# A change to a kernel

A Trainium2 kernel in Tile. Each change is traced through the code before it is run; then its result is given, and at the end why.

## The inputs

From the reference program:

~~~python
D_MODEL = 1024
BATCH = 1
SEQ = 1024
DEPTH = 1
D_INNER = 2 * D_MODEL
D_ATTN = D_INNER // 2
D_SSM = D_INNER - D_ATTN
SB_HEAD_DIM = 64
SB_HEADS = D_ATTN // SB_HEAD_DIM
SSM_HEAD_DIM = 64
SSM_HEADS = D_SSM // SSM_HEAD_DIM
SSM_GROUPS = 2
SSM_STATE = 128
CONV_WIDTH = 4
SSD_CHUNK = 128
Q_BLOCK = 128
NORM_EPS = 1e-6
D_XBC = D_SSM + 2 * SSM_GROUPS * SSM_STATE
D_PROJ = 4 * D_ATTN + D_XBC + SSM_HEADS + D_SSM
DT_MIN = 1e-3
DT_MAX = 1e-1
kernel_name = "hybrid_stickbreak_ssd_layer"
_drawn_inputs = setup_inputs
def setup_inputs(seed: int = 0) -> dict:
    key = jax.random.key(seed)
    ks = jax.random.split(key, 16)
    f = jnp.float32
    nrm = jax.random.normal
    x = nrm(ks[0], (BATCH, SEQ, D_MODEL), f)
    c = nrm(ks[1], (BATCH, D_MODEL), f)
    w_ada = nrm(ks[2], (DEPTH, D_MODEL, 3 * D_MODEL), f) * D_MODEL ** -0.5
    b_ada = 0.02 * nrm(ks[3], (DEPTH, 3 * D_MODEL), f)
    norm_in_gain = 1.0 + 0.1 * nrm(ks[4], (DEPTH, D_MODEL), f)
    w_in = nrm(ks[5], (DEPTH, D_MODEL, D_PROJ), f) * D_MODEL ** -0.5
    conv_w = nrm(ks[6], (DEPTH, CONV_WIDTH, D_XBC), f) * CONV_WIDTH ** -0.5
    conv_b = 0.02 * nrm(ks[7], (DEPTH, D_XBC), f)
    dt0 = jnp.exp(jax.random.uniform(ks[8], (DEPTH, SSM_HEADS), f, math.log(DT_MIN), math.log(DT_MAX)))
    dt_bias = dt0 + jnp.log(-jnp.expm1(-dt0))
    a_log = jnp.log(jax.random.uniform(ks[9], (DEPTH, SSM_HEADS), f, 1.0, 16.0))
    d_skip = 1.0 + 0.1 * nrm(ks[10], (DEPTH, SSM_HEADS), f)
    sb_norm_gain = 1.0 + 0.1 * nrm(ks[11], (DEPTH, D_ATTN), f)
    ssm_norm_gain = 1.0 + 0.1 * nrm(ks[12], (DEPTH, D_SSM), f)
    w_out = nrm(ks[13], (DEPTH, D_INNER, D_MODEL), f) * D_INNER ** -0.5
    norm_f_gain = 1.0 + 0.1 * nrm(ks[14], (D_MODEL,), f)
    return {"x": x, "c": c, "w_ada": w_ada, "b_ada": b_ada, "norm_in_gain": norm_in_gain,
            "w_in": w_in, "conv_w": conv_w, "conv_b": conv_b, "dt_bias": dt_bias,
            "a_log": a_log, "d_skip": d_skip, "sb_norm_gain": sb_norm_gain,
            "ssm_norm_gain": ssm_norm_gain, "w_out": w_out, "norm_f_gain": norm_f_gain}
def setup_inputs(seed=0):
    import zlib
    import numpy as np
    out = dict(_drawn_inputs(seed))
    spreads = {}
    factors = {'conv_b': 7.982, 'd_skip': 4.35}
    for name, (base, spread) in spreads.items():
        noise = np.random.default_rng([zlib.crc32(name.encode()), seed]).standard_normal(out[name].shape)
        drawn = base * np.exp(spread * noise) if base else spread * noise
        out[name] = jnp.asarray(drawn.astype(out[name].dtype))
    for name, factor in factors.items():
        out[name] = (out[name] * factor).astype(out[name].dtype)
    return out
~~~

## The kernel

This version passes the check below.

~~~python
from contextlib import ExitStack
import concourse.bass as bass
import concourse.tile as tile
from concourse import mybir
from concourse.masks import make_identity
from concourse._compat import with_exitstack
F32 = mybir.dt.float32
F32R = mybir.dt.float32r
AF = mybir.ActivationFunctionType
ALU = mybir.AluOpType
AX = mybir.AxisListType
P = 128
S = 1024
D = 1024
KT = 8
TB = 8
HALF = 512
DP = 6672
EPS = 1e-6
C_Q, C_K, C_V, C_Z, C_XBC, C_DT, C_ZS = 0, 1024, 2048, 3072, 4096, 5632, 5648
@with_exitstack
def hybrid_layer_kernel(
    ctx: ExitStack,
    tc: tile.TileContext,
    x: bass.AP,
    c: bass.AP,
    w_ada: bass.AP,
    b_ada: bass.AP,
    norm_in_gain: bass.AP,
    w_in: bass.AP,
    conv_w: bass.AP,
    conv_b: bass.AP,
    dt_bias: bass.AP,
    a_log: bass.AP,
    d_skip: bass.AP,
    sb_norm_gain: bass.AP,
    ssm_norm_gain: bass.AP,
    w_out: bass.AP,
    norm_f_gain: bass.AP,
    out: bass.AP,
):
    nc = tc.nc
    V, A, G, T, SP = nc.vector, nc.scalar, nc.gpsimd, nc.tensor, nc.sync
    cp = ctx.enter_context(tc.tile_pool(name="cp", bufs=1))
    hp = ctx.enter_context(tc.tile_pool(name="hp", bufs=1))
    wp = ctx.enter_context(tc.tile_pool(name="wp", bufs=2))
    sp = ctx.enter_context(tc.tile_pool(name="sp", bufs=2))
    dr = ctx.enter_context(tc.tile_pool(name="dr", bufs=1, space=bass.MemoryType.DRAM))
    pj = ctx.enter_context(tc.tile_pool(name="pj", bufs=3, space=bass.MemoryType.PSUM))
    pz = ctx.enter_context(tc.tile_pool(name="pz", bufs=2, space=bass.MemoryType.PSUM))
    pt = ctx.enter_context(tc.tile_pool(name="pt", bufs=2, space=bass.MemoryType.PSUM))
    pv = ctx.enter_context(tc.tile_pool(name="pv", bufs=1, space=bass.MemoryType.PSUM))
    uid = [0]
    def mk(pool, tag, shape, dtype=F32, bufs=None):
        uid[0] += 1
        kw = {} if bufs is None else {"bufs": bufs}
        return pool.tile(shape, dtype, tag=tag, name=f"{tag}_{uid[0]}", **kw)
    def const(name, shape, dtype=F32):
        return cp.tile(shape, dtype, tag=name, name=name)
    def big(dtype=F32):
        return mk(sp, "big", [P, S], dtype, bufs=8)
    def bank(pool, tag):
        return mk(pool, tag, [P, HALF])
    rows = mk(sp, "cbm", [P, 2, P], bufs=2)[:, 0, :]
    SP.dma_start(rows[0:8, :], c.rearrange("o (k p) -> (o k) p", p=P))
    SP.dma_start(rows[8:24, :], b_ada[:, 0:2048].rearrange("o (k p) -> (o k) p", p=P))
    SP.dma_start(rows[24:32, :], norm_in_gain.rearrange("o (k p) -> (o k) p", p=P))
    ident = const("ident", [P, P])
    make_identity(nc, ident)
    ones = const("ones", [P, P])
    G.memset(ones, 1.0)
    eps_t = const("eps_t", [P, 2])
    G.memset(eps_t[:, 0:1], EPS)
    G.memset(eps_t[:, 1:2], 4.0 * EPS)
    pr = bank(pv, "pv")
    T.transpose(pr[:, :32], rows[0:32, :], ident[0:32, 0:32])
    cols = const("cols", [P, P])
    V.tensor_copy(cols[:, 0:32], pr[:, :32])
    cact = const("cact", [P, 8])
    A.activation(cact, cols[:, 0:8], AF.Tanh, scale=0.5)
    V.scalar_tensor_tensor(cact, cact, 1.0, cols[:, 0:8], op0=ALU.add, op1=ALU.mult)
    V.tensor_scalar_mul(cact, cact, 0.5)
    def late_consts():
        tri = const("tri", [P, P])
        G.affine_select(out=tri, in_=ones, compare_op=ALU.is_ge, fill=0.0, base=0,
                        pattern=[[1, P]], channel_multiplier=-1)
        tmp4 = mk(sp, "st", [P, 4, P], bufs=2)
        trigt = tmp4[:, 0, :]
        G.affine_select(out=trigt, in_=ones, compare_op=ALU.is_gt, fill=0.0, base=0,
                        pattern=[[-1, P]], channel_multiplier=1)
        rowb = tmp4[:, 1, :]
        G.dma_start(rowb[0:48, :], conv_w.rearrange("o t (k p) -> (o t k) p", p=P))
        G.dma_start(rowb[48:60, :], conv_b.rearrange("o (k p) -> (o k) p", p=P))
        G.dma_start(rowb[60:68, :], sb_norm_gain.rearrange("o (k p) -> (o k) p", p=P))
        G.dma_start(rowb[68:76, :], ssm_norm_gain.rearrange("o (k p) -> (o k) p", p=P))
        dsk = const("dsk", [8, 2])
        G.dma_start(dsk, d_skip.rearrange("o (k e) -> (o k) e", e=2))
        dtb = const("dtb", [P, 16])
        G.dma_start(dtb, dt_bias.broadcast_to([P, 16]))
        alog = const("alog", [P, 16])
        G.dma_start(alog, a_log.broadcast_to([P, 16]))
        dsk_rows = tmp4[0:8, 2, :]
        V.tensor_copy(dsk_rows.rearrange("k (e r) -> k e r", e=2),
                      dsk.unsqueeze(2).broadcast_to([8, 2, 64]))
        pr = bank(pv, "pv")
        T.transpose(pr[:, :76], rowb[0:76, :], ident[0:76, 0:76])
        V.tensor_copy(cols[:, 32:108], pr[:, :76])
        pr = bank(pv, "pv")
        T.transpose(pr[:, :8], dsk_rows, ident[0:8, 0:8])
        dcol = const("dcol", [P, 8])
        V.tensor_copy(dcol, pr[:, :8])
        cw = const("cw", [P, 60])
        V.tensor_scalar_mul(cw, cols[:, 32:92], 0.5)
        aneg = const("aneg", [P, 16])
        A.activation(aneg, alog, AF.Exp)
        V.tensor_scalar_mul(aneg, aneg, -1.0)
        return tri, trigt, tmp4[:, 3, :], dtb, dcol, cw, aneg
    def run(gen):
        for _ in gen:
            pass
    def chain(*gens):
        for g_ in gens:
            yield from g_
    def weave(*parts, until_first=False):
        live = [[g_, tot, 0.0] for g_, tot in parts]
        head = live[0]
        while live if not until_first else head in live:
            it = min(live, key=lambda z: z[2] / z[1])
            try:
                it[2] += next(it[0])
            except StopIteration:
                live.remove(it)
    h_hi, h_lo = [None] * KT, [None] * KT
    def split_w(raw, hi_ap, lo_ap):
        A.copy(hi_ap, raw)
        G.tensor_tensor(lo_ap, raw, hi_ap.bitcast(F32), op=ALU.subtract)
    def wtile(dtype, tag):
        return mk(wp, tag, [P, S], dtype)
    last_w = [None]
    def load_f(col):
        raw = wtile(F32, "raw")
        last_w[0] = SP.dma_start(raw[:, :KT * P].rearrange("p (k f) -> p k f", f=P),
                                 w_in[0][:, col:col + P].rearrange("(k p) f -> p k f", p=P))
        return raw
    def split_f(raw):
        n = KT * P
        whi, wlo = wtile(F32R, "whi"), wtile(F32R, "wlo")
        split_w(raw[:, :n], whi[:, :n], wlo[:, :n])
        return whi, wlo
    def mm_f(ps, whi, wlo, k):
        ws = slice(k * P, (k + 1) * P)
        for n, (w, h) in enumerate(((whi, h_hi[k]), (whi, h_lo[k]), (wlo, h_hi[k]))):
            for b in range(2):
                T.matmul(ps[b], w[:, ws], h[:, b * HALF:(b + 1) * HALF],
                         start=(k == 0 and n == 0), stop=(k == KT - 1 and n == 2))
    def inproj_f(col, res):
        whi, wlo = split_f(load_f(col))
        ps = [bank(pj, "pj"), bank(pj, "pj")]
        for k in range(KT):
            mm_f(ps, whi, wlo, k)
            yield 1.3
        res.append(ps)
    def inproj_v(vc, with_dt, v_tiles, dt_raw):
        n = 272 if with_dt else 256
        wts = {}
        for k0, k1 in (((0, 3), (3, 6), (6, 8)) if with_dt else ((0, 4), (4, 8))):
            nk = k1 - k0
            if k0 < 6:
                raw, whi, wlo = wtile(F32, "raw"), wtile(F32R, "whi"), wtile(F32R, "wlo")
            else:
                raw, whi, wlo = big(), big(F32R), big(F32R)
            rv = raw[:, :nk * n].rearrange("p (k f) -> p k f", f=n)
            rs = slice(k0 * P, k1 * P)
            SP.dma_start(rv[:, :, :256], w_in[0][rs, C_V + vc * 256:C_V + (vc + 1) * 256]
                         .rearrange("(k p) f -> p k f", p=P))
            if with_dt:
                SP.dma_start(rv[:, :, 256:272], w_in[0][rs, C_DT:C_DT + 16]
                             .rearrange("(k p) f -> p k f", p=P))
            split_w(raw[:, :nk * n], whi[:, :nk * n], wlo[:, :nk * n])
            for k in range(k0, k1):
                wts[k] = (whi, wlo, slice((k - k0) * n, (k - k0 + 1) * n))
        for i in range(TB):
            ps = bank(pj, "pj")
            ts_ = slice(i * P, (i + 1) * P)
            for k in range(KT):
                whi, wlo, ws = wts[k]
                T.matmul(ps[:, :n], h_hi[k][:, ts_], whi[:, ws], start=(k == 0), stop=False)
                T.matmul(ps[:, :n], h_hi[k][:, ts_], wlo[:, ws], start=False, stop=False)
                T.matmul(ps[:, :n], h_lo[k][:, ts_], whi[:, ws], start=False, stop=(k == KT - 1))
            for j in range(2):
                A.copy(v_tiles[j][:, i * P:(i + 1) * P], ps[:, j * P:(j + 1) * P])
            if with_dt:
                V.tensor_tensor(dt_raw[:, i, :], ps[:, 256:272], dtb, op=ALU.add)
            yield 2.6
    def v_alloc():
        return [mk(sp, "v", [P, S], bufs=3) for _ in range(2)]
    xt = []
    ssq = const("ssq", [P, TB])
    rstd = const("rstd", [P, TB])
    for i in range(TB):
        t = big()
        SP.dma_start(t, x[0, i * P:(i + 1) * P, :])
        xt.append(t)
    def aw_tile(k, s):
        n = 2 * k + s
        if n < 8:
            tag = f"h{'hl'[s]}{7 - k}"
            return hp.tile([P, KT, P], F32, tag=tag, name=f"aw{n}")
        tag, bufs = (("bc", 4), ("v", 3), ("bc", 4), ("v", 3), ("bc", 4), ("v", 3), ("bc", 4), ("be", 3))[n - 8]
        return mk(sp, tag, [P, KT, P], bufs=bufs)
    aws = []
    first = []
    for k in range(KT):
        pair = []
        for s in range(2):
            aw = aw_tile(k, s)
            SP.dma_start(aw, w_ada[0][:, s * D + k * P:s * D + (k + 1) * P]
                         .rearrange("(k p) f -> p k f", p=P))
            pair.append(aw)
        aws.append(pair)
        if k < 2:
            first.append(load_f(C_XBC + (10 if k == 0 else 8) * P))
    for i in range(TB):
        junk = mk(sp, "om", [P, 1028], bufs=2)
        A.activation(junk[:, :S], xt[i], AF.Square, accum_out=ssq[:, i:i + 1])
        A.activation(rstd[:, i:i + 1], ssq[:, i:i + 1], AF.Sqrt, scale=1.0 / D, bias=eps_t[:, 0:1])
        V.reciprocal(rstd[:, i:i + 1], rstd[:, i:i + 1])
        V.tensor_scalar_mul(xt[i], xt[i], rstd[:, i:i + 1])
    shc = const("shc", [P, 8])
    gsc = const("gsc", [P, 8])
    for n in range(2):
        whi, wlo = mk(sp, "sq", [P, S], F32R, bufs=2), mk(sp, "be", [P, S], F32R, bufs=3)
        split_w(first[n], whi, wlo)
        first[n] = (whi, wlo)
    ps_c = [bank(pj, "pj"), bank(pj, "pj")]
    ps_b = [bank(pj, "pj"), bank(pz, "pz")]
    def modulate(k):
        pa = bank(pv, "pv")
        for kk in range(KT):
            T.matmul(pa[:, 1:2], aws[k][1][:, kk, :], cact[:, kk:kk + 1],
                     start=(kk == 0), stop=(kk == KT - 1))
        acc = mk(sp, "cd", [P, P], bufs=2)
        V.tensor_scalar_mul(acc, aws[k][0][:, 0, :], cact[:, 0:1])
        for kk in range(1, KT):
            V.scalar_tensor_tensor(acc, aws[k][0][:, kk, :], cact[:, kk:kk + 1], acc,
                                   op0=ALU.mult, op1=ALU.add)
        T.matmul(pa[:, 0:1], acc, ones[:, 0:1], start=True, stop=True)
        V.tensor_tensor(shc[:, k:k + 1], pa[:, 0:1], cols[:, 8 + k:9 + k], op=ALU.add)
        V.tensor_tensor(gsc[:, k:k + 1], pa[:, 1:2], cols[:, 16 + k:17 + k], op=ALU.add)
        V.tensor_scalar(gsc[:, k:k + 1], gsc[:, k:k + 1], 1.0, cols[:, 24 + k:25 + k],
                        op0=ALU.add, op1=ALU.mult)
        hh = hp.tile([P, S], F32R, tag=f"hh{k}", name=f"hh{k}")
        hl = hp.tile([P, S], F32R, tag=f"hl{k}", name=f"hl{k}")
        hf = mk(sp, "at", [P, S], bufs=2)
        for hb in range(2):
            ptt = bank(pt, "pt")
            for q in range(4):
                i = hb * 4 + q
                T.transpose(ptt[:, q * P:(q + 1) * P], xt[i][:, k * P:(k + 1) * P], ident)
            sl = slice(hb * HALF, (hb + 1) * HALF)
            A.activation(hf[:, sl], ptt, AF.Identity, scale=gsc[:, k:k + 1], bias=shc[:, k:k + 1])
        V.tensor_copy(hh, hf)
        V.tensor_tensor(hl[:, :HALF], hf[:, :HALF], hh[:, :HALF].bitcast(F32), op=ALU.subtract)
        G.tensor_tensor(hl[:, HALF:], hf[:, HALF:], hh[:, HALF:].bitcast(F32), op=ALU.subtract)
        h_hi[k], h_lo[k] = hh, hl
    modulate(0)
    for k in range(KT):
        if k + 1 < KT:
            modulate(k + 1)
        mm_f(ps_c, *first[0], k)
        mm_f(ps_b, *first[1], k)
    tri, trigt, acT, dtb, dcol, cw, aneg = late_consts()
    def conv_post(j, ps, dst):
        u = mk(sp, "om", [P, 1028], bufs=2)
        G.memset(u[:, 0:3], 0.0)
        for b in range(2):
            A.copy(u[:, 3 + b * HALF:3 + (b + 1) * HALF], ps[b])
        V.tensor_scalar(dst, u[:, 3:3 + S], cw[:, 36 + j:37 + j], cw[:, 48 + j:49 + j],
                        op0=ALU.mult, op1=ALU.add)
        for tap in range(2, -1, -1):
            V.scalar_tensor_tensor(dst, u[:, tap:tap + S], cw[:, 12 * tap + j:12 * tap + j + 1],
                                   dst, op0=ALU.mult, op1=ALU.add)
        th = mk(sp, "th", [P, S], bufs=1)
        A.activation(th, dst, AF.Tanh)
        V.scalar_tensor_tensor(dst, th, 1.0, dst, op0=ALU.add, op1=ALU.mult)
    def conv_tile(j, dst):
        res = []
        yield from inproj_f(C_XBC + j * P, res)
        conv_post(j, res[0], dst)
    u_d = dr.tile([KT, P, S], F32, tag="u_d", name="u_d")
    y_d = dr.tile([KT, P, S], F32, tag="y_d", name="y_d")
    sq_s = mk(sp, "sq", [P, S], bufs=2)
    xs = [None] * 8
    Cg, Bg = [None, None], [None, None]
    Cg[0] = mk(sp, "bc", [P, S], bufs=4)
    Bg[0] = mk(sp, "bc", [P, S], bufs=4)
    conv_post(10, ps_c, Cg[0])
    conv_post(8, ps_b, Bg[0])
    v_cur = v_alloc()
    tmp3 = mk(sp, "st", [P, 4, P], bufs=2)
    dt_raw = tmp3[:, 3, :].rearrange("p (i h) -> p i h", h=16)
    run(inproj_v(0, True, v_cur, dt_raw))
    def xs_tiles(js):
        for j in js:
            xs[j] = big()
            yield from conv_tile(j, xs[j])
    def bc_tiles(g):
        Cg[g] = mk(sp, "bc", [P, S], bufs=4)
        yield from conv_tile(10 + g, Cg[g])
        Bg[g] = mk(sp, "bc", [P, S], bufs=4)
        yield from conv_tile(8 + g, Bg[g])
    dt_f = dt_raw.rearrange("p i h -> p (i h)")
    ex = tmp3[:, 0, :]
    V.scalar_tensor_tensor(ex, dt_f, -1.0, dt_f, op0=ALU.mult, op1=ALU.min)
    A.activation(ex, ex, AF.Exp)
    den = tmp3[:, 1, :]
    V.tensor_scalar_add(den, ex, 2.0)
    V.reciprocal(den, den)
    V.tensor_tensor(ex, ex, den, op=ALU.mult)
    usq = den
    V.tensor_tensor(usq, ex, ex, op=ALU.mult)
    ser = tmp3[:, 2, :]
    NT = 10
    V.tensor_scalar(ser, usq, 1.0 / (2 * NT + 1), 1.0 / (2 * NT - 1), op0=ALU.mult, op1=ALU.add)
    for n in range(NT - 2, -1, -1):
        V.tensor_tensor(ser, ser, usq, op=ALU.mult)
        V.tensor_scalar_add(ser, ser, 1.0 / (2 * n + 1))
    V.tensor_tensor(ser, ser, ex, op=ALU.mult)
    dt_t = const("dt_t", [P, TB, 16])
    dt_tf = dt_t.rearrange("p i h -> p (i h)")
    V.tensor_scalar(dt_tf, dt_f, 0.0, None, op0=ALU.max)
    V.scalar_tensor_tensor(dt_tf, ser, 2.0, dt_tf, op0=ALU.mult, op1=ALU.add)
    ld = tmp3[:, 1, :].rearrange("p (i h) -> p i h", h=16)
    ldf = ld.rearrange("p i h -> p (i h)")
    V.tensor_tensor(ld, dt_t, aneg.unsqueeze(1).broadcast_to([P, TB, 16]), op=ALU.mult)
    pr = bank(pt, "pt")
    T.matmul(pr[:, 0:P], tri, ldf, start=True, stop=True)
    T.matmul(pr[:, P:2 * P], trigt, ldf, start=True, stop=True)
    T.matmul(pr[:, 2 * P:3 * P], ldf, tri, start=True, stop=True)
    acum = const("acum", [P, TB, 16])
    V.tensor_copy(acum.rearrange("p i h -> p (i h)"), pr[:, 0:P])
    dte = const("dte", [P, TB, 16])
    A.activation(dte.rearrange("p i h -> p (i h)"), pr[:, P:2 * P], AF.Exp)
    V.tensor_copy(acT, pr[:, 2 * P:3 * P])
    acT_d = dr.tile([P, P], F32, tag="acT_d", name="acT_d")
    A.dma_start(acT_d, acT)
    run(xs_tiles(range(0, 4)))
    def ssd_group(g):
        Ct, Bt = Cg[g], Bg[g]
        st = None
        hs = slice(8 * g, 8 * g + 8)
        for ch in range(TB):
            ts_ = slice(ch * P, (ch + 1) * P)
            abc = mk(sp, "be", [P, 8, P], bufs=3)
            r0 = ch * 16 + 8 * g
            A.dma_start(abc, acT_d[r0:r0 + 8, :].unsqueeze(0).broadcast_to([P, 8, P]))
            m = mk(sp, "at", [P, 8, P], bufs=2)
            for h in range(8):
                V.tensor_scalar(m[:, h, :], abc[:, h, :], acum[:, ch, 8 * g + h:8 * g + h + 1], 0.0,
                                op0=ALU.subtract, op1=ALU.min)
            A.activation(m, m, AF.Exp)
            A.activation(abc, abc, AF.Exp)
            cd = mk(sp, "cdy", [P, 8], bufs=2)
            V.tensor_copy(cd, abc[:, :, P - 1])
            pc = bank(pt, "pt")
            T.matmul(pc[:, 0:P], Bt[:, ts_], Ct[:, ts_], start=True, stop=True)
            T.transpose(pc[:, P:2 * P], Bt[:, ts_], ident)
            cbm = mk(sp, "cbm", [P, 2, P], bufs=2)
            V.tensor_tensor(cbm[:, 0, :], pc[:, 0:P], tri, op=ALU.mult)
            V.tensor_copy(cbm[:, 1, :], pc[:, P:2 * P])
            V.tensor_tensor(m, m, cbm[:, 0:1, :].broadcast_to([P, 8, P]), op=ALU.mult)
            px = bank(pt, "pt")
            for j in range(4):
                T.transpose(px[:, j * P:(j + 1) * P], xs[4 * g + j][:, ts_], ident)
            xd = mk(sp, "yo", [P, 2, 8, 64], bufs=2)
            V.tensor_tensor(xd[:, 0], px.rearrange("p (h r) -> p h r", r=64),
                            dt_t[:, ch, hs].unsqueeze(2).broadcast_to([P, 8, 64]), op=ALU.mult)
            py = bank(pz, "pz")
            if ch > 0:
                G.tensor_tensor(abc, abc, Ct[:, ts_].unsqueeze(1).broadcast_to([P, 8, P]), op=ALU.mult)
            for j in range(4):
                for e in range(2):
                    h = 2 * j + e
                    po = py[64 * e:64 * e + 64, j * P:(j + 1) * P]
                    T.matmul(po, xd[:, 0, h, :], m[:, h, :], start=True, stop=(ch == 0))
                if ch > 0:
                    for e in range(2):
                        h = 2 * j + e
                        po = py[64 * e:64 * e + 64, j * P:(j + 1) * P]
                        T.matmul(po, st[:, h, :], abc[:, h, :], start=False, stop=True)
            for j in range(4):
                jj = 4 * g + j
                V.scalar_tensor_tensor(xs[jj][:, ts_], xs[jj][:, ts_], dcol[:, jj:jj + 1],
                                       py[:, j * P:(j + 1) * P], op0=ALU.mult, op1=ALU.add)
            if ch < TB - 1:
                G.tensor_tensor(xd[:, 1], xd[:, 0],
                                dte[:, ch, hs].unsqueeze(2).broadcast_to([P, 8, 64]), op=ALU.mult)
                pst = bank(pv, "pv")
                T.matmul(pst, cbm[:, 1, :], xd[:, 1].rearrange("p h r -> p (h r)"), start=True, stop=True)
                nst = mk(sp, "st", [P, 8, 64], bufs=2)
                psv = pst.rearrange("p (h r) -> p h r", r=64)
                if ch == 0:
                    V.tensor_copy(nst, psv)
                else:
                    V.tensor_tensor(nst, st, cd.unsqueeze(2).broadcast_to([P, 8, 64]), op=ALU.mult)
                    V.tensor_tensor(nst, nst, psv, op=ALU.add)
                st = nst
            yield 3.4
    def gate_ssm(j):
        res = []
        yield from inproj_f(C_ZS + j * P, res)
        ps = res[0]
        th = mk(sp, "th", [P, S], bufs=1)
        for b in range(2):
            sl = slice(b * HALF, (b + 1) * HALF)
            A.activation(th[:, sl], ps[b], AF.Tanh, scale=0.5)
            V.scalar_tensor_tensor(th[:, sl], th[:, sl], 1.0, ps[b], op0=ALU.add, op1=ALU.mult)
        V.tensor_tensor(xs[j], xs[j], th, op=ALU.mult)
        SP.dma_start(u_d[j], xs[j])
        if j == 0:
            A.activation(sq_s, xs[j], AF.Square)
        else:
            sq = mk(sp, "om", [P, 1028], bufs=2)
            A.activation(sq[:, :S], xs[j], AF.Square)
            G.tensor_tensor(sq_s, sq_s, sq[:, :S], op=ALU.add)
    def row_rstd(sq, eps_i, name):
        pr_ = bank(pt, "pt")
        for i in range(TB):
            T.matmul(pr_[:, i:i + 1], sq[:, i * P:(i + 1) * P], ones[:, 0:1], start=True, stop=True)
        r = const(name, [P, TB])
        A.activation(r, pr_[:, 0:TB], AF.Sqrt, scale=1.0 / D, bias=eps_t[:, eps_i:eps_i + 1])
        V.reciprocal(r, r)
        return r
    sq_a_box = []
    def chunks(w):
        if w <= 512:
            return [(0, max(w, 256))]
        if w == 640:
            return [(0, 384), (384, 256)]
        return [(0, 512), (512, w - 512)] if w != 768 else [(0, 512), (512, 256)]
    def qk(p, box):
        qs, k1 = [None, None], [None, None]
        res = []
        yield from inproj_f(C_Q + p * P, res)
        ps = res.pop()
        for e in range(2):
            qs[e] = big(F32R)
        for b in range(2):
            sl = slice(b * HALF, (b + 1) * HALF)
            for e in range(2):
                lo, hi = 64 * e, 64 * e + 64
                ol, oh = 64 * (1 - e), 64 * (1 - e) + 64
                A.copy(qs[e][lo:hi, sl], ps[b][lo:hi, :])
                V.tensor_tensor(qs[e][ol:oh, sl], ps[b][lo:hi, :], qs[e][lo:hi, sl].bitcast(F32),
                                op=ALU.subtract)
        yield from inproj_f(C_K + p * P, res)
        ps = res.pop()
        k2 = mk(sp, "bc", [P, S], F32R, bufs=4)
        for e in range(2):
            k1[e] = big(F32R)
        for b in range(2):
            sl = slice(b * HALF, (b + 1) * HALF)
            for e in range(2):
                lo, hi = 64 * e, 64 * e + 64
                ol, oh = 64 * (1 - e), 64 * (1 - e) + 64
                A.copy(k1[e][lo:hi, sl], ps[b][lo:hi, :])
                V.tensor_copy(k1[e][ol:oh, sl], ps[b][lo:hi, :])
                V.tensor_tensor(k2[lo:hi, sl], ps[b][lo:hi, :], k1[e][lo:hi, sl].bitcast(F32),
                                op=ALU.subtract)
        box[p] = (qs, k1, k2)
    zgs = {}
    def zgate(p):
        res = []
        yield from inproj_f(C_Z + p * P, res)
        ps = res.pop()
        zg = mk(sp, "bc", [P, S], bufs=4)
        for b in range(2):
            sl = slice(b * HALF, (b + 1) * HALF)
            A.activation(zg[:, sl], ps[b], AF.Tanh, scale=0.5)
            V.scalar_tensor_tensor(zg[:, sl], zg[:, sl], 1.0, ps[b], op0=ALU.add, op1=ALU.mult)
        V.tensor_scalar(zg, zg, cols[:, 92 + p:93 + p], 0.5, op0=ALU.mult, op1=ALU.mult)
        zgs[p] = zg
    def attn_block(pav, qs, k1, k2, v_t, i, q):
        W = (i + 1) * P
        ats = []
        for e in range(2):
            lo, hi = 64 * e, 64 * e + 64
            be = mk(sp, "be", [P, S], bufs=3)
            om = mk(sp, "om", [P, 1028], bufs=2)
            G.memset(om[:, W:W + 1], 1.0)
            for (c0, cw_) in chunks(W):
                pzt = bank(pz, "pz")
                T.matmul(pzt[:, :cw_], qs[e][:, i * P:(i + 1) * P], k1[e][:, c0:c0 + cw_],
                         start=True, stop=False)
                T.matmul(pzt[:, :cw_], qs[e][lo:hi, i * P:(i + 1) * P], k2[lo:hi, c0:c0 + cw_],
                         start=False, stop=True)
                use = min(cw_, W - c0)
                A.activation(be[:, c0:c0 + use], pzt[:, :use], AF.Sigmoid, scale=0.125)
                A.activation(om[:, c0:c0 + use], pzt[:, :use], AF.Sigmoid, scale=-0.125)
            G.affine_select(out=be[:, W - P:W], in_=be[:, W - P:W], compare_op=ALU.is_gt,
                            fill=0.0, base=0, pattern=[[-1, P]], channel_multiplier=1)
            G.affine_select(out=om[:, W - P:W], in_=om[:, W - P:W], compare_op=ALU.is_gt,
                            fill=1.0, base=0, pattern=[[-1, P]], channel_multiplier=1)
            omr = om[:, 0:W][:, ::-1]
            V.tensor_tensor_scan(omr, omr, omr, 1.0, op0=ALU.mult, op1=ALU.bypass)
            V.tensor_tensor(be[:, :W], be[:, :W], om[:, 1:W + 1], op=ALU.mult)
            at = mk(sp, "at", [P, S], bufs=2)
            for j0 in range(0, i + 1, 4):
                j1 = min(i + 1, j0 + 4)
                ptt = bank(pt, "pt")
                for j in range(j0, j1):
                    T.transpose(ptt[:, (j - j0) * P:(j - j0 + 1) * P], be[:, j * P:(j + 1) * P], ident)
                if e == 0:
                    A.copy(at[:, j0 * P:j1 * P], ptt[:, :(j1 - j0) * P])
                else:
                    V.tensor_copy(at[:, j0 * P:j1 * P], ptt[:, :(j1 - j0) * P])
            ats.append(at)
            yield 0.35 * (i + 1)
        for j in range(i + 1):
            for e in range(2):
                T.matmul(pav[64 * e:64 * e + 64, q * P:(q + 1) * P],
                         v_t[:, j * P + 64 * e:j * P + 64 * e + 64],
                         ats[e][:, j * P:(j + 1) * P], start=(j == 0), stop=(j == i))
        yield 0.001
    def attn(p, box, v_t, late=False):
        qs, k1, k2 = box.pop(p)
        yo = mk(sp, "yo", [P, S], bufs=2)
        if p == 0:
            sq_a_box.append(mk(sp, "sq", [P, S], bufs=2))
        sq_a = sq_a_box[0]
        for hb in (1, 0):
            pav = bank(pv, "pv")
            for q in (3, 2, 1, 0):
                yield from attn_block(pav, qs, k1, k2, v_t, 4 * hb + q, q)
            sl = slice(hb * HALF, (hb + 1) * HALF)
            if p == 0:
                A.activation(sq_a[:, sl], pav, AF.Square)
            else:
                sq = mk(sp, "th", [P, S], bufs=1)
                A.activation(sq[:, sl], pav, AF.Square)
                G.tensor_tensor(sq_a[:, sl], sq_a[:, sl], sq[:, sl], op=ALU.add)
            if late:
                A.copy(yo[:, sl], pav)
            else:
                V.tensor_tensor(yo[:, sl], pav, zgs[p][:, sl], op=ALU.mult)
        if late:
            yos[p] = yo
        else:
            SP.dma_start(y_d[p], yo)
    yos = {}
    def gate_late(p):
        yield from zgate(p)
        V.tensor_tensor(yos[p], yos[p], zgs[p], op=ALU.mult)
        SP.dma_start(y_d[p], yos[p])
    row = {}
    def gate_row():
        gate_b = mk(sp, "sq", [P, S], bufs=2)
        for k in range(KT):
            gw = wtile(F32, "raw")
            SP.dma_start(gw[:, :D], w_ada[0][k * P:(k + 1) * P, 2048:3072])
            if k == 0:
                V.tensor_scalar_mul(gate_b, gw[:, :D], cact[:, 0:1])
            else:
                V.scalar_tensor_tensor(gate_b, gw[:, :D], cact[:, k:k + 1], gate_b,
                                       op0=ALU.mult, op1=ALU.add)
            yield 0.3
        gw = wtile(F32, "raw")
        SP.dma_start(gw[0:1, :D], b_ada[:, 2048:3072])
        V.tensor_tensor(gate_b[0:1, :], gate_b[0:1, :], gw[0:1, :D], op=ALU.add)
        for b in range(2):
            sl = slice(b * HALF, (b + 1) * HALF)
            pg = bank(pj, "pj")
            T.matmul(pg, ones, gate_b[:, sl], start=True, stop=True)
            V.tensor_copy(gate_b[:, sl], pg)
        yield 1.7
        row["gate"] = gate_b
    def load_wout(base, hi_t, lo_t, tags=("raw",)):
        for k in range(KT):
            raw = wtile(F32, tags[k % len(tags)])
            SP.dma_start(raw[:, :D], w_out[0][base + k * P:base + (k + 1) * P, :])
            A.copy(hi_t[k], raw[:, :D])
            (G if k % 2 else V).tensor_tensor(lo_t[k], raw[:, :D], hi_t[k].bitcast(F32), op=ALU.subtract)
    def load_y(src, i, gain):
        yr = mk(sp, "bc", [P, KT, P], bufs=4)
        V.tensor_copy(yr[:, 0, 0:1], mark)
        SP.dma_start(yr, src[:, :, i * P:(i + 1) * P].rearrange("k p t -> p k t"))
        if gain is not None:
            G.tensor_tensor(yr, yr, cols[:, gain:gain + 8].unsqueeze(2).broadcast_to([P, KT, P]), op=ALU.mult)
        yh = wtile(F32R, "whi")[:, :S]
        yl = wtile(F32R, "wlo")[:, :S]
        yf = yr.rearrange("p k t -> p (k t)")
        A.copy(yh, yf)
        V.tensor_tensor(yl, yf, yh.bitcast(F32), op=ALU.subtract)
        return yh, yl
    def outproj(yh, yl, w_h, w_l, res):
        ps = [bank(pj, "pj"), bank(pj, "pj")]
        for k in range(KT):
            ks = slice(k * P, (k + 1) * P)
            for n, (y, w) in enumerate(((yh, w_h[k]), (yh, w_l[k]), (yl, w_h[k]))):
                for b in range(2):
                    T.matmul(ps[b], y[:, ks], w[:, b * HALF:(b + 1) * HALF],
                             start=(k == 0 and n == 0), stop=(k == KT - 1 and n == 2))
            yield 1.3
        res.append(ps)
    t2_d = dr.tile([TB, P, D], F32, tag="t2_d", name="t2_d")
    mark = const("mark", [P, 1])
    def out_ssm():
        V.tensor_copy(mark, zgs[7][:, 0:1])
        wo_h = [hp.tile([P, S], F32R, tag=f"hh{k}", name=f"woh{k}") for k in range(KT)]
        wo_l = [hp.tile([P, S], F32R, tag=f"hl{k}", name=f"wol{k}") for k in range(KT)]
        with tc.issue_after(last_w[0].ins):
            load_wout(1024, wo_h, wo_l, ("raw", "whi", "wlo"))
        for i in range(TB):
            with tc.issue_after(last_w[0].ins):
                yh, yl = load_y(u_d, i, 100)
            res = []
            yield from outproj(yh, yl, wo_h, wo_l, res)
            ps = res[0]
            t2 = mk(sp, "bc", [P, S], bufs=4)
            V.tensor_copy(t2[:, 0:1], mark)
            with tc.issue_after(last_w[0].ins):
                SP.dma_start(t2, x[0, i * P:(i + 1) * P, :])
            t3 = mk(sp, "th", [P, S], bufs=1)
            for b in range(2):
                sl = slice(b * HALF, (b + 1) * HALF)
                V.scalar_tensor_tensor(t3[:, sl], ps[b], r_s[:, i:i + 1], row["gate"][:, sl],
                                       op0=ALU.mult, op1=ALU.mult)
            G.tensor_tensor(t2, t2, t3, op=ALU.add)
            SP.dma_start(t2_d[i], t2)
    weave((ssd_group(0), 27.0), (chain(bc_tiles(1), xs_tiles(range(4, 8))), 62.0))
    box = {}
    weave((ssd_group(1), 27.0), (chain(*[gate_ssm(j) for j in range(4)], qk(0, box)), 63.0))
    weave((attn(0, box, v_cur[0]), 25.0),
          (chain(zgate(0), *[gate_ssm(j) for j in range(4, 8)], qk(1, box)), 73.0))
    r_s = row_rstd(sq_s, 1, "r_s")
    for p in range(1, 7):
        v_here = v_cur[p % 2]
        parts, tot = ([zgate(p)], 31.0) if p < 6 else ([], 21.0)
        if p % 2 == 1:
            v_cur = v_alloc()
            parts.append(inproj_v((p + 1) // 2, False, v_cur, None))
            tot += 21.0
        if p == 2:
            parts.append(gate_row())
            tot += 4.0
        parts.append(qk(p + 1, box))
        weave((attn(p, box, v_here, p == 6), 25.0), (chain(*parts), tot))
    tail = chain(gate_late(6), zgate(7), out_ssm())
    weave((attn(7, box, v_cur[1]), 55.0), (tail, 104.0), until_first=True)
    r_a = row_rstd(sq_a_box[0], 0, "r_a")
    gf_b = mk(sp, "v", [P, S], bufs=3)
    SP.dma_start(gf_b, norm_f_gain.unsqueeze(0).broadcast_to([P, D]))
    slots = [("big", 8)] * 8 + [("v", 3)] * 2 + [("be", 3)] * 3 + [("at", 2)] * 2 + [("sq", 2)]
    wa = [mk(sp, t_, [P, S], F32R, bufs=n_) for t_, n_ in slots]
    for w_ in wa[10:]:
        V.tensor_copy(w_[:, 0:2], r_a[:, 0:2])
    wa_h, wa_l = wa[0::2], wa[1::2]
    with tc.issue_after(last_w[0].ins):
        load_wout(0, wa_h, wa_l)
    run(tail)
    fs = const("fs", [P, TB])
    for i in range(TB):
        yh, yl = load_y(y_d, i, None)
        res = []
        run(outproj(yh, yl, wa_h, wa_l, res))
        ps = res[0]
        t2 = mk(sp, "om", [P, 1028], bufs=2)[:, :S]
        V.tensor_copy(t2[:, 0:1], r_a[:, i:i + 1])
        SP.dma_start(t2, t2_d[i])
        r = mk(sp, "yo", [P, S], bufs=2)
        for b in range(2):
            sl = slice(b * HALF, (b + 1) * HALF)
            V.scalar_tensor_tensor(r[:, sl], ps[b], r_a[:, i:i + 1], row["gate"][:, sl],
                                   op0=ALU.mult, op1=ALU.mult)
        V.tensor_tensor(r, r, t2, op=ALU.add)
        sq = mk(sp, "th", [P, S], bufs=1)
        A.activation(sq, r, AF.Square, accum_out=fs[:, i:i + 1])
        A.activation(fs[:, i:i + 1], fs[:, i:i + 1], AF.Sqrt, scale=1.0 / D, bias=eps_t[:, 0:1])
        V.reciprocal(fs[:, i:i + 1], fs[:, i:i + 1])
        V.scalar_tensor_tensor(r, r, fs[:, i:i + 1], gf_b, op0=ALU.mult, op1=ALU.mult)
        SP.dma_start(out[0, i * P:(i + 1) * P, :], r)
_INS = ["x", "c", "w_ada", "b_ada", "norm_in_gain", "w_in", "conv_w", "conv_b", "dt_bias", "a_log",
        "d_skip", "sb_norm_gain", "ssm_norm_gain", "w_out", "norm_f_gain"]
_OUTS = [((1, S, D), "float32")]
def kernel(**inputs):
    import numpy as _np
    import concourse.bacc as _bacc
    import concourse.tile as _tile
    from concourse import mybir as _mybir
    from concourse.bass_utils import run_bass_kernel_spmd as _run
    nc = _bacc.Bacc("TRN2", target_bir_lowering=False, num_devices=1)
    arrays, args = {}, []
    for name in _INS:
        a = _np.ascontiguousarray(inputs[name])
        arrays[f"in_{name}_dram"] = a
        args.append(nc.dram_tensor(f"in_{name}_dram", a.shape, _mybir.dt.from_np(a.dtype), kind="ExternalInput").ap())
    for i, (shape, dtype) in enumerate(_OUTS):
        dt = _mybir.dt.from_np(_np.dtype(dtype))
        args.append(nc.dram_tensor(f"out_{i}_dram", shape, dt, kind="ExternalOutput").ap())
    with _tile.TileContext(nc, schedule_with_timeline_sim=True) as tc:
        hybrid_layer_kernel(tc, *args)
    r = _run(nc, [arrays], core_ids=[0])
    got = tuple(r.results[0][f"out_{i}_dram"] for i in range(len(_OUTS)))
    return got[0]
~~~

## The check

Each version is built for the chip and then run in the instruction-level simulator with its race detector on. The run must end, and the outputs must be finite and agree with the reference within bounds. A version can fail by a data race, a semaphore race, a deadlock, NaN or inf, wrong values, a read of memory that it has not written, or a refusal by the build. The simulator fills memory that was never written with NaN and refuses most reads of bytes that still belong to an earlier tile. Tile gives a tile its slot at its first write; tiles of one tag take their slots in the order in which the code first writes them, while other ready work may be reordered; a deadlock over slots is found when the kernel is built.

## Change 1, to the kernel above

~~~diff
--- before.py
+++ after.py
@@ -581,8 +581,11 @@
             A.copy(hi_t[k], raw[:, :D])
             (G if k % 2 else V).tensor_tensor(lo_t[k], raw[:, :D], hi_t[k].bitcast(F32), op=ALU.subtract)
     def load_y(src, i, gain):
-        yr = mk(sp, "bc", [P, KT, P], bufs=4)
-        V.tensor_copy(yr[:, 0, 0:1], mark)
+        if gain is not None and i < 3:
+            yr = mk(sp, "big", [P, KT, P], bufs=8)
+        else:
+            yr = mk(sp, "bc", [P, KT, P], bufs=4)
+        V.tensor_copy(yr[:, 0, 0:1], marks[0 if gain is not None else 6])
         SP.dma_start(yr, src[:, :, i * P:(i + 1) * P].rearrange("k p t -> p k t"))
         if gain is not None:
             G.tensor_tensor(yr, yr, cols[:, gain:gain + 8].unsqueeze(2).broadcast_to([P, KT, P]), op=ALU.mult)
@@ -603,9 +606,9 @@
             yield 1.3
         res.append(ps)
     t2_d = dr.tile([TB, P, D], F32, tag="t2_d", name="t2_d")
-    mark = const("mark", [P, 1])
+    marks = {n: const(f"mark{n}", [P, 1]) for n in (0, 2, 6)}
     def out_ssm():
-        V.tensor_copy(mark, zgs[7][:, 0:1])
+        V.tensor_copy(marks[0], zgs[7][:, 0:1])
         wo_h = [hp.tile([P, S], F32R, tag=f"hh{k}", name=f"woh{k}") for k in range(KT)]
         wo_l = [hp.tile([P, S], F32R, tag=f"hl{k}", name=f"wol{k}") for k in range(KT)]
         with tc.issue_after(last_w[0].ins):
@@ -616,8 +619,8 @@
             res = []
             yield from outproj(yh, yl, wo_h, wo_l, res)
             ps = res[0]
-            t2 = mk(sp, "bc", [P, S], bufs=4)
-            V.tensor_copy(t2[:, 0:1], mark)
+            t2 = big() if i < 3 else mk(sp, "bc", [P, S], bufs=4)
+            V.tensor_copy(t2[:, 0:1], marks[0])
             with tc.issue_after(last_w[0].ins):
                 SP.dma_start(t2, x[0, i * P:(i + 1) * P, :])
             t3 = mk(sp, "th", [P, S], bufs=1)
@@ -625,6 +628,9 @@
                 sl = slice(b * HALF, (b + 1) * HALF)
                 V.scalar_tensor_tensor(t3[:, sl], ps[b], r_s[:, i:i + 1], row["gate"][:, sl],
                                        op0=ALU.mult, op1=ALU.mult)
+            if i in (2, 6):
+                V.tensor_copy(marks[i], t3[:, 0:1])
+                row[i] = True
             G.tensor_tensor(t2, t2, t3, op=ALU.add)
             SP.dma_start(t2_d[i], t2)
     weave((ssd_group(0), 27.0), (chain(bc_tiles(1), xs_tiles(range(4, 8))), 62.0))
@@ -647,13 +653,16 @@
         weave((attn(p, box, v_here, p == 6), 25.0), (chain(*parts), tot))
     tail = chain(gate_late(6), zgate(7), out_ssm())
     weave((attn(7, box, v_cur[1]), 55.0), (tail, 104.0), until_first=True)
+    while 2 not in row:
+        next(tail)
     r_a = row_rstd(sq_a_box[0], 0, "r_a")
     gf_b = mk(sp, "v", [P, S], bufs=3)
     SP.dma_start(gf_b, norm_f_gain.unsqueeze(0).broadcast_to([P, D]))
     slots = [("big", 8)] * 8 + [("v", 3)] * 2 + [("be", 3)] * 3 + [("at", 2)] * 2 + [("sq", 2)]
     wa = [mk(sp, t_, [P, S], F32R, bufs=n_) for t_, n_ in slots]
-    for w_ in wa[10:]:
-        V.tensor_copy(w_[:, 0:2], r_a[:, 0:2])
+    for w_ in wa:
+        V.tensor_copy(w_[:, 0:1], r_a[:, 0:1])
+        V.tensor_copy(w_[:, 1:2], marks[2])
     wa_h, wa_l = wa[0::2], wa[1::2]
     with tc.issue_after(last_w[0].ins):
         load_wout(0, wa_h, wa_l)
~~~

### Trace

1. The diff, hunk by hunk.
 - `load_y`: for `gain is not None and i < 3`, `yr` moves from tag "bc" (4 slots) to "big" (8 slots). The seed copy reads `marks[0]` or `marks[6]`.
 - `mark` becomes three `cp` tiles: `mark0`, `mark2`, `mark6`.
 - `out_ssm` head: `marks[0]` is written from `zgs[7]`.
 - `out_ssm` loop: `t2` is `big()` for i < 3, else "bc", seeded from `marks[0]`.
 - `out_ssm`, i = 2 and 6: `marks[i]` is copied from `t3[:, 0:1]`, and `row[i] = True`.
 - Main body: `while 2 not in row: next(tail)` stands before `row_rstd`.
 - All 16 `wa` tiles get column 0 from `r_a` and column 1 from `marks[2]`. Before, only `wa[10:]` got columns 0:2.

2. Space. `cp` grows by two [P, 1] tiles, 64 bytes at 32-byte padding. The total is close, so in bytes:
 - hp 16 x 4096 = 65536; wp 6 x 4096 = 24576; big 32768.
 - cbm 2048, st 4096, sq 8192, be 12288, bc 16384, v 12288, at 8192, th 4096, cd 1024, yo 8192: together 76800.
 - om 2 x 4128 = 8256; cdy 64.
 - cp: seven 512-byte tiles = 3584; cw 256; dtb, alog, aneg 192; eleven small tiles of 32 without the marks 352; three marks 96. Together 4480.
 - Sum: 65536 + 24576 + 32768 + 76800 + 8256 + 64 + 4480 = 212480. The Trainium skill's SBUF page gives about 208 KiB usable, 212992. A few hundred bytes remain, so it fits. The [P, KT, P] tile is 4096 bytes, the size of a "big" slot, so that tag does not grow.

3. Who holds "big" when `out_ssm` starts? `qk(7, box)` is traced in the weave of p = 6 and takes four (two `qs`, two `k1`). The four of p = 6 are last read in `attn(6)`, traced before the last weave. `xs[0..7]` end in `gate_ssm`, far earlier. Four slots thus come free for `out_ssm`.
 - i = 0: `yr`, `t2`; i = 1: `yr`, `t2`; i = 2: `yr` is the fifth. It can take the slot of the i = 0 `yr`, whose last readers are `A.copy(yh, yf)` and the subtraction into `yl`, both traced inside `load_y` of i = 0. The i = 2 `t2` takes the next released one, at the latest that of the i = 0 `t2` after `SP.dma_start(t2_d[i], t2)`.
 - No holder has an accessor traced after the tile that needs its slot.

4. Can the eight "big" tiles of `wa` precede a "big" tile of `out_ssm`? They live until the last outproj, so that would be a circular wait. Run the weave: `attn(7)` yields 2 x 0.35 x 36 = 25.2 over 55, ending at ratio 0.458. The tail reaches about 0.458 x 104 = 47.6. `gate_late(6)` and `zgate(7)` take 10.4 each, leaving 26.8 for outprojs of 10.4, so the weave ends inside the matmuls of i = 2. At that point `t2` of i = 2 has not been created. `while 2 not in row: next(tail)` closes this: `row[2] = True` is set after `t2` is created, and the same `next` runs on through the add, the store and `load_y(u_d, 3, 100)` to the first yield of outproj 3. From i = 3 on both branches choose "bc". All six "big" tiles, with every access to them, precede `wa` in the trace.

5. Can `next(tail)` raise StopIteration? `row[2]` is set with five trips still to come and yields in each. It does not. `row` also holds the key "gate"; integers 2 and 6 do not clash with it.

6. Slots across the pause at outproj 3. Held with later accessors: `yh`, `yl` (one slot each of whi, wlo), two pj banks, `gate_b` in sq, and `wo_h`, `wo_l` in hp. Traced in between: `row_rstd` takes a pt bank; `gf_b` and two `wa` tiles take three v slots; three be, two at, one sq; `load_wout(0, ...)` uses only "raw" by its default tags. v: gf_b + 2 = 3 of 3, once `attn(7)` has finished with `v_cur`. sq: `gate_b` + 1 = 2 of 2, `sq_a` being last read in `row_rstd`. pj, whi and wlo are untouched. After the pause `run(tail)` needs bc, th, whi, wlo, pj, none of which `wa` holds. The final loop uses bc, om, yo, th, whi, wlo, pj.

7. A circular wait through raw slots? `raw` for k = 2 of `load_wout(0)` waits for `A.copy(hi_t[0], ...)` and the subtraction into `lo_t[0]`. They wait for the seeds of `wa[0]` and `wa[1]`, which wait for "big" releases and `marks[2]`. `marks[2]` comes from `t3` of i = 2, which needs outproj 2. That needs `wo_h`, `wo_l`, loaded by the earlier `load_wout(1024, ...)`, whose raw tiles come first in tag order. The store of `t2` for i = 2 is also traced earlier on SP. Every arrow points back in the trace.

8. Is every mark written before it is read? `marks[0]`: first statement of `out_ssm`, before any `load_y`. `marks[2]`: step 4. `marks[6]`: written at i = 6; its reader is `load_y(y_d, i, None)`, traced after `run(tail)`. `t3[:, 0:1]` is written by the b = 0 pass before the copy; `t3` holds the single th slot, and its next writer waits for that reader.

9. Values. The seeds go into columns 0 and 1 of each `wa` tile, and `load_wout` rewrites all 1024 columns: `A.copy(hi_t[k], raw[:, :D])`, then V or G into `lo_t[k]`. For odd k G overwrites what V seeded; Tile records that write-after-write with a semaphore. `yr` and `t2` seeds are overwritten whole by their DMAs, again ordered as tracked writes. The arithmetic is unchanged.

10. Operand legality. `V.tensor_copy(w_[:, 0:1], r_a[:, 0:1])` is fp32 to float32r in SBUF, one element per partition, at a 4-byte multiple; column 1 starts at byte 4, aligned. The Trainium skill's alignment rule is met. It does not say whether a one-element float32r output meets some builder rule; before it was two elements wide. `issue_after(last_w[0].ins)` acts on SP only, and `last_w[0]` is the load of `zgate(7)`, traced before `out_ssm`, so its edges point backwards.

11. Reused "big" slots held attention operands of p = 6, or of p = 7 for `wa`. The new seed is the first write, and it waits for the matmul readers to finish; the DMA that follows waits for the seed. DRAM reads of `u_d` and `y_d` follow tracked writes of those tiles.

12. Weighing. The riskiest new access is the first write of the eight "big" `wa` tiles against the "big" tiles of `out_ssm`; `while 2 not in row` closes it. Space fits by a few hundred bytes. What remains is the one-column float32r seed and that thin margin. The forecast is a pass.

Verdict before the run: it passes the check (chance of passing: 88 in 100).

### Result

The version passed the check.

## Why change 1 passed

A near version deadlocked:

~~~text
DeadlockException: Deadlock detected!
Tile big_1488_9591 (needed by I-9592, InstTensorCopy from kernel.py::623) is waiting for a slot of tag 'big' of pool 'sp' (bufs=8); all of that tag's slots are held by big_1464_9493, big_1465_9494, big_1466_9495, big_1467_9496, big_1468_9497, big_1469_9498, big_1470_9499, big_1471_9500.
Tile om_1546_10129 (needed by I-10130, InstTensorCopy from kernel.py::674) is waiting for a slot of tag 'om' of pool 'sp' (bufs=2); all of that tag's slots are held by om_1530_9989, om_1538_10059.
[cut]
~~~

From that version to this one:

~~~diff
--- before.py
+++ after.py
@@ -631,4 +631,5 @@
             if i in (2, 6):
                 V.tensor_copy(marks[i], t3[:, 0:1])
+                row[i] = True
             G.tensor_tensor(t2, t2, t3, op=ALU.add)
             SP.dma_start(t2_d[i], t2)
@@ -653,4 +654,6 @@
     tail = chain(gate_late(6), zgate(7), out_ssm())
     weave((attn(7, box, v_cur[1]), 55.0), (tail, 104.0), until_first=True)
+    while 2 not in row:
+        next(tail)
     r_a = row_rstd(sq_a_box[0], 0, "r_a")
     gf_b = mk(sp, "v", [P, S], bufs=3)
~~~

The risk was two users of tag "big". `t2 = big() if i < 3` in `out_ssm` needs slots, while the first eight `wa` tiles take all eight and keep them until the last `outproj`.

The rule comes from the stated Tile behaviour: tiles of one tag get slots in first-write order. The message confirms the shortage.

The weave with `until_first=True` leaves the tail at about 47.6 cost units, inside `outproj` for i = 2 by hand count, before that trip's `t2` exists. Here `while 2 not in row: next(tail)` runs the tail past `row[i] = True`, so every "big" tile of `out_ssm` comes before `wa`. From i = 3, `yr` and `t2` use "bc".

The near version lacks these lines. Its `big_1488_9591` waits while `big_1464_9493` to `big_1471_9500` hold all eight slots. Those eight are the "big" part of `wa`. Eight other `wa` tiles and eight raw tiles account for names 1472 to 1487, so 1488 is the first tile made on resuming, the pending `t2`. The `wa` tiles are read by the final loop, whose `yr` tiles are seeded from `marks[6]`; that mark comes from `t3` of i = 6, and the single th slot stays with `t3` of i = 2 until the add into the blocked `t2`. The waiting "om" tile is likely the consequence: by the name count its two holders are the final loop's `t2` for i = 0 and 1, whose stores into `t2_d` come before the blocked tile, but whose reader `V.tensor_tensor(r, r, t2, op=ALU.add)` needs outprojs that cannot run.

The trace in hindsight. The forecast was right. Step 4 decided it: it placed the pause inside the matmuls of i = 2 and named the loop that moves the last "big" `t2` ahead of `wa`; the near run's message agrees. The recount confirms 25.2, 47.6, 26.8, 10.4 and the 212480-byte sum, with a few hundred bytes spare.

Step 11 is false in "or of p = 7 for `wa`": p = 7 held only four of the eight slots, so others were last held by `yr` or `t2` of `out_ssm`. Also false there is "the DMA that follows waits for the seed" as applied to `wa`, which `A.copy` and the subtraction fill; the DMA goes to `raw`. The pass settles the doubts over the one-column float32r seed and the space margin in the build; a chip was not run.

To carry over. When temporaries of a paused generator move to a tag that a later block fills with long-lived tiles, count where the generator pauses and check that all its tiles of that tag are first written before that block.
